# A change to a kernel

A Trainium2 kernel in raw Bass. Each change is traced through the code before it is run; then its result is given, and at the end why.

## The inputs

From the reference program:

~~~python
D_MODEL = 1024
BATCH = 1
SEQ = 256
DEPTH = 2
GRID_W = 64
CTX_LEN = 256
EPS = 1e-6
M_HEADS = 4
M_DH = D_MODEL // M_HEADS
M_WIDTH = M_HEADS * M_DH
M_CHUNK = 128
A_HEADS = 8
A_DH = D_MODEL // (2 * A_HEADS)
A_WIDTH = A_HEADS * 2 * A_DH
Q_BLOCK = 128
ROPE_BASE = 10000.0
H_WIDTH = D_MODEL
H_EMB = 33
H_FFN = 64
H_DECAY_MIN_PCT = 0.3
H_DECAY_MAX_PCT = 1.5
SHORT_CONV = 3
N_EXPERTS = 32
N_GROUPS = 4
TOPK_GROUPS = 1
TOP_K = 2
D_EXPERT = 512
MOE_BLOCK = 128
IN_SPLITS = (M_WIDTH, M_WIDTH, M_WIDTH, M_WIDTH, 4 * M_HEADS,
             A_WIDTH, A_WIDTH, A_WIDTH,
             H_WIDTH, H_WIDTH, H_WIDTH,
             3 * D_MODEL)
D_IN = sum(IN_SPLITS)
kernel_name = 'hybrid_mlstm_diffattn_hyena_moe_dit'
~~~

The reference program's inputs, by name, type and shape:

~~~text
x: float32 [1, 256, 1024]
c: float32 [1, 1024]
ctx: float32 [1, 256, 1024]
c_ctx: float32 [1024]
mod_w: float32 [2, 1024, 6144]
mod_b: float32 [2, 6144]
norm1_g: float32 [2, 1024]
norm2_g: float32 [2, 1024]
w_in: float32 [2, 1024, 13328]
merge_b: float32 [2, 3072]
m_conv_w: float32 [2, 3, 2048]
m_conv_b: float32 [2, 2048]
m_gate_b: float32 [2, 16]
m_norm_g: float32 [2, 256]
a_qnorm_g: float32 [2, 64]
a_knorm_g: float32 [2, 64]
a_lambda: float32 [2, 4, 64]
a_subln_g: float32 [2, 128]
h_conv_w: float32 [2, 3, 3072]
h_conv_b: float32 [2, 3072]
h_ffn_w1: float32 [2, 33, 64]
h_ffn_b1: float32 [2, 64]
h_ffn_w2: float32 [2, 64, 64]
h_ffn_b2: float32 [2, 64]
h_ffn_w3: float32 [2, 64, 2048]
h_freq: float32 [2, 64]
h_decay: float32 [2, 2048]
h_bias: float32 [2, 1024]
w_br_m: float32 [2, 1024, 1024]
w_br_a: float32 [2, 1024, 1024]
w_br_h: float32 [2, 1024, 1024]
w_out: float32 [2, 1024, 1024]
router_w: float32 [1024, 32]
router_b: float32 [32]
e_w1: float32 [2, 32, 1024, 512]
e_w3: float32 [2, 32, 1024, 512]
e_w2: float32 [2, 32, 512, 1024]
~~~

## The kernel

This version passes the check below. Parts that the changes do not touch are left out, as marked.

~~~python
import math
from contextlib import ExitStack, contextmanager
import numpy as np
import concourse.bass as bass
from concourse import mybir
P = 128
D = 1024
KC = D // P
SEQ = 256
NTOK = 2 * SEQ
DEPTH = 2
EPS = 1e-6
# ... lines 13 to 18 left out
SLOT = 128
# ... lines 20 to 31 left out
C_MCW, C_MCB = 40, 88
C_HCW, C_HCB, C_HBIAS = 104, 176, 200
C_QG, C_KG, C_SUB, C_MN = 208, 209, 210, 211
C_FREQ, C_FB1, C_FB2, C_GB = 213, 214, 215, 216
N_COLS = 217
SH1, SC1, G1, SH2, SC2, G2 = (8 * i for i in range(6))
# ... lines 38 to 77 left out
        self.A = A
@contextmanager
def stage(nc, *names):
    sems = [nc.alloc_semaphore(name) for name in names]
    yield sems
    for s in sems:
        nc.sync.sem_clear(s)
    nc.all_engine_barrier()
    for s in sems:
        nc.release_semaphore(s)
def accumulate(pe, out, lhs, rhs, n):
    for k in range(n):
        last = pe.matmul(out, lhs(k), rhs(k), start=(k == 0), stop=(k == n - 1))
    return last
# ... lines 92 to 96 left out
def remainder(v, lo, raw, hi):
    return v.tensor_tensor(lo, raw, hi.bitcast(F32), ALU.subtract)
def split_accumulate(pe, out, lhs, rhs, n, before=None):
# ... lines 100 to 105 left out
        last = pe.matmul(out, l_hi, r_lo, start=False, stop=(k == n - 1))
# ... lines 107 to 122 left out
def spans(l):
    return (0, 2) if l < DEPTH - 1 else (SEQ, 1)
# ... lines 125 to 137 left out
def load_constants(sp, K):
    constants = [(K.ident, K.A["d_ident"]), (K.group64, K.A["d_group64"]),
                 (K.rot, K.A["d_rot"]), (K.before, K.A["d_before"]), (K.iota, K.A["d_iota"]),
# ... lines 141 to 173 stand in the diff
            (K.f(181.25, H_FFN)[0:H_FFN, :], A["d_fw2"][l]), (K.f(181.5, 2), A["d_negt"]),
            (K.f(182, 2 * D)[0:H_FFN, :], A["d_fw3"][l]), (K.f(190, 2 * D), A["d_delta"][l]),
            (K.dft, A["d_dft"])]
def stage_norm_filter(nc, K, l):
    first = l == 0
    names = ("consts_in", "late_consts_in", "ones_set", "tanh_done", "silu_done", "modulated", "mod_step", "layer_done", "sin_in", "sin_done", "decay_done", "taps_made", "taps_summed", "rn_step",
             "spectra_done", "copied", "chain", "acts", "hidden", "padded", "x_squared", "x_summed", "meaned", "rooted", "rstd_done",
             "scaled", "h_done", "h_rounded", "h_split")
    with stage(nc, *names) as (consts_in, late_consts_in, ones_set, tanh_done, silu_done, modulated, mod_step, layer_done, sin_in, sin_done, decay_done, taps_made, taps_summed, rn_step,
# ... lines 183 to 185 left out
        zT, w1, w2, neg_t, w3, delta, _ = (dst for dst, _ in filter_consts(K, l))
        delta_step = 19 if first else 10
        total = K.ps[:, 7, :]
        rstd = K.f(198, NTOK)
# ... lines 190 to 205 left out
        def _(sp):
            if first:
                load_first(sp, K)
            for s in range(2):
                K.early.issue(sp, s, *hyena_tile(K, l, s, s))
            if first:
                load_constants(sp, K)
            else:
                K.early.hand_over(sp, 3, consts_in)
                sp.sem_inc(late_consts_in, 16)
            if first:
                K.first.wait(sp, 6)
            if not first:
                sp.wait_ge(consts_in, 16)
                sp.wait_ge(late_consts_in, 16)
        @block.tensor
        def _(pe):
# ... lines 223 to 231 left out
            else:
                pe.wait_ge(consts_in, 16)
# ... lines 234 to 255 left out
            pe.wait_ge(padded, 2)
# ... lines 257 to 274 left out
            pe.wait_ge(meaned, 1)
            for q in range(8):
                cs, ft, half = q // 4, q // 2 % 2, q % 2
# ... lines 278 to 282 left out
        def _(v):
            ch = Chain(v, chain)
            if first:
                v.memset(K.ones, 1.0).then_inc(ones_set, 1)
                v.memset(K.eps, EPS).then_inc(ones_set, 1)
# ... lines 288 to 367 left out
        def _(act):
# ... lines 369 to 387 left out
            for q in range(8):
                if q >= 2:
                    act.wait_ge(taps_made, q - 1)
                act.activation(decay[q % 2], delta[:, (q % 4) * 512:(q % 4) * 512 + 512], ACT.Exp,
                               scale=neg_t[:, q // 4:q // 4 + 1]).then_inc(decay_done, 1)
# ... lines 393 to 396 left out
            def shift(k):
                act.wait_ge(scaled, k + 1)
                for s in range(2):
                    t = slice(s * SEQ, s * SEQ + SEQ)
                    act.activation(raw[:, k, t], raw[:, k, t], ACT.Identity, scale=K.gain[:, l, 0, k, s:s + 1],
                                   bias=K.mod[:, 48 * l + SH1 + k, s:s + 1]).then_inc(h_done, 1)
# ... lines 403 to 413 left out
            for q in range(8):
                cs, ft, half = q // 4, q // 2 % 2, q % 2
# ... lines 416 to 420 left out
def stage_hyena(nc, K, l):
    t0, ns = spans(l)
    nt = ns * SEQ
    names = ("tile_in0", "tile_in1", "tile_used", "projected", "centred", "convolved", "z_ready", "z_turned",
             "z_copied", "analysed", "mixed", "synthesised", "descaled", "unit_out", "chain", "w_rounded", "w_split")
    with stage(nc, *names) as (tile_in0, tile_in1, tile_used, projected, centred, convolved, z_ready, z_turned,
# ... lines 427 to 450 left out
        def _(sp):
            def load(u, s):
                sp.dma_start(*hyena_tile(K, l, u, s)).then_inc(tile_in[s], 16)
            prefetch(sp, KC, load, lambda u: sp.wait_ge(w_split, u * 3 + 3), K.early, tile_in)
            for s in range(2):
                sp.wait_ge(w_split, (KC - 2 + s) * 3 + 3)
                K.early.issue(sp, s, *merge_tile(K, l, 2, s, s))
        @block.tensor
        def _(pe):
# ... lines 460 to 467 left out
            def turn(u, s):
                pe.wait_ge(z_ready, u + 1)
                pe.wait_ge(z_copied, u)
                for q in range(2 * ns):
                    last = pe.transpose(turned[:, q * P:q * P + P], z[s][:, q * P:q * P + P], K.ident)
                last.then_inc(z_turned, 1)
# ... lines 474 to 507 left out
        def _(act):
# ... lines 509 to 516 left out
            def unit(u, s, more=True):
                for j, out in enumerate((x0[s], x1, vv)):
# ... lines 519 to 524 left out
                    act.activation(out, projection(j, s), ACT.Identity, scale=K.cols[:, l, bass.ds(col, 1)],
                                   bias=K.cols[:, l, bass.ds(u + (C_HCB + 8 * j), 1)]).then_inc(centred, 1)
# ... lines 527 to 588 left out
def stage_merge(nc, K, l, branch, first):
    t0, ns = spans(l)
    nt = ns * SEQ
    order = {2: 0, 1: 1, 0: 2}[branch]
    with stage(nc, "tile_in0", "tile_in1", "cond_in", "cond_tanh", "cond_ready", "mod_in0", "mod_in1", "modulated", "mod_step", "first_rounded", "first_split", "w_rounded", "w_split", "y_rounded", "y_split", "projected", "tanh_done", "gated",
# ... lines 594 to 604 left out
        y_hi, y_lo = halves(K, 132, 148, KC * NTOK, KC)
# ... lines 606 to 735 left out
    t0, ns = spans(l)
    nt = ns * SEQ
    with stage(nc, "tile_in0", "tile_in1", "projected", "added", "squared", "summed", "w_rounded", "w_split", "y_rounded",
               "y_split") as (tile_in0, tile_in1, projected, added, squared, summed, w_rounded, w_split, y_rounded,
# ... lines 740 to 743 left out
        y_hi, y_lo = halves(K, 48, 152, KC * NTOK, KC)
        @block.sync
        def _(sp):
            def load(u, s):
                sp.dma_start(*out_tile(K, l, u, s)).then_inc(tile_in[s], 16)
            prefetch(sp, KC // 2, load, lambda u: sp.wait_ge(w_split, u + 1), K.early, tile_in)
            for dst, src in moe_consts(K, l):
                K.early.issue(sp, 3, dst, src)
            for n, (dst, src) in enumerate(expert_tiles(K, l, 0, 0)):
                K.early.issue(sp, n // 2, dst, src)
# ... lines 754 to 813 left out
    t0, ns = spans(l)
    nt = ns * SEQ
# ... lines 816 to 818 left out
    names = ("consts_in", "tile_in0", "tile_in1", "lam_step", "lam_sum", "q_projected", "k_projected", "v_projected",
             "squared", "v_copied", "summed", "rooted", "normed", "rotated", "roped", "scored", "maxed", "exped",
             "weighted", "turned", "copied", "mixed", "o_squared", "o_summed", "o_rooted", "unit_out", "chain", "acts",
             "q_split", "zeroed", "root_logs", "o_logs", "w_rounded", "w_split", "vt_copied", "v_turned")
# ... lines 823 to 850 left out
        def _(sp):
            sp.dma_start(rope, K.A["d_rope"]).then_inc(consts_in, 16)
            def load(u, s):
                sp.dma_start(*attention_tile(K, l, u, s)).then_inc(tile_in[s], 16)
            prefetch(sp, KC, load, lambda u: sp.wait_ge(w_split, u * 3 + 3), K.early, tile_in)
            for s in range(2):
                sp.wait_ge(w_split, (KC - 2 + s) * 3 + 3)
                K.early.issue(sp, s, *merge_tile(K, l, 1, s, s))
            sp.wait_ge(consts_in, 16)
# ... lines 860 to 869 left out
            def products(j, t, ks):
                w_hi, w_lo = W[(1, 2, 0)[j]]
                for k in ks:
                    out = K.ps[:, j, t:]
                    pe.matmul(out, w_hi[:, k, :], K.Hhi[:, k, t:], start=(k == 0), stop=False)
                    pe.matmul(out, w_lo[:, k, :], K.Hhi[:, k, t:], start=False, stop=False)
                    last = pe.matmul(out, w_hi[:, k, :], K.Hlo[:, k, t:], start=False, stop=(k == KC - 1))
                return last
# ... lines 878 to 910 left out
            def turn(u, n):
                pe.wait_ge(weighted, u * nq + n + 1)
                pe.wait_ge(copied, u * nq + n)
                for b in range(qtiles[n][1] // P):
                    last = pe.transpose(K.ps[:, 6, b * P:b * P + P], w[n % 2][:, b * P:b * P + P], K.ident)
                last.then_inc(turned, 1)
# ... lines 917 to 1141 left out
def stage_gates(nc, K, l):
    names = ("weights_in", "masks_in", "projected", "biased", "logged", "acts", "scanned", "turned", "spread", "copied",
             "w_rounded", "w_split")
    with stage(nc, *names) as (weights_in, masks_in, projected, biased, logged, acts, scanned, turned, spread,
# ... lines 1146 to 1152 left out
        B, A, M, E, zero = (K.f(114 + 2 * i, NTOK)[0:36, :] for i in range(5))
        M_all = K.f(118, NTOK)
        @block.sync
        def _(sp):
            for n in range(2):
                K.early.issue(sp, n, *mlstm_tile(K, l, n))
            sp.dma_start(sel, K.A["d_sel"]).then_inc(masks_in, 16)
            sp.dma_start(K.masks, K.A["d_masks"]).then_inc(masks_in, 16)
            K.early.hand_over(sp, 3, weights_in)
            sp.wait_ge(masks_in, 32)
# ... lines 1163 to 1181 left out
        def _(act):
            act.preload_act_table_set(LN_EXP)
            act.wait_ge(weights_in, 16)
            round_off(act, wg_hi, wg).then_inc(w_rounded, 1)
            act.wait_ge(biased, 3)
            act.activation(mag[64:100, :], mag[64:100, :], ACT.Exp, scale=-1.0).then_inc(acts, 1)
            act.wait_ge(acts, 1)
            act.activation(mag[64:100, :], mag[64:100, :], ACT.Ln, bias=1.0).then_inc(acts, 1)
            act.wait_ge(scanned, 9)
            act.activation(E, E, ACT.Exp, scale=-1.0).then_inc(acts, 1)
            for r in range(8):
                act.wait_ge(spread, r + 1)
                act.activation(K.neg_m[:, r, :], K.ps[:, 2 + r % 4, :], ACT.Copy).then_inc(copied, 1)
            act.wait_ge(copied, 8)
        @block.vector
        def _(v):
# ... lines 1198 to 1233 left out
            cols = K.ps[:, 1, 0:288].rearrange("p (j t r) -> p j t r", j=2, t=4)
            v.tensor_copy(K.gate_cols, cols).then_inc(logged, 1)
            v.wait_ge(logged, 5)
def stage_mlstm(nc, K, l):
    t0, ns = spans(l)
    nt = ns * SEQ
# ... lines 1240 to 1243 left out
    with stage(nc, *names) as (raw_in0, raw_in1, w_rounded, w_split, qk_projected, centred, tapped, tanhed, qk_ready, v_projected,
# ... lines 1245 to 1260 left out
        banks = [K.ps[:, 4, :], K.ps[:, 5, :], K.ps[:, 6, :], K.ps[:, 6, :]]
# ... lines 1262 to 1270 left out
        def _(sp):
            for n in range(2):
                K.early.hand_over(sp, n, raw_in[n])
            for n in range(2, TOTAL // 2):
                sp.wait_ge(w_split, 2 * n - 2)
                sp.dma_start(*mlstm_tile(K, l, n)).then_inc(raw_in[n % 2], 16)
# ... lines 1277 to 1332 left out
        def _(act):
# ... lines 1334 to 1343 left out
            def prepare(h):
                def centre(j):
# ... lines 1346 to 1349 left out
                    act.activation(qk[j][:, j % 2, first[j]:], K.ps[:, j, first[j]:], ACT.Identity,
                                   scale=K.cols[:, l, bass.ds(col, 1)],
                                   bias=K.cols[:, l, bass.ds(h * 2 + (C_MCB + 8 * (j // 2) + j % 2), 1)]).then_inc(centred, 1)
# ... lines 1353 to 1398 left out
        def _(v):
# ... lines 1400 to 1423 left out
            def weights(h):
# ... lines 1425 to 1441 left out
                for n in range(8):
# ... lines 1443 to 1449 left out
                    v.wait_ge(exped, h * 8 + (n + 1))
# ... lines 1451 to 1454 left out
            def outputs(h):
                for n, (t, d) in enumerate(outs):
# ... lines 1457 to 1467 left out
                    v.reciprocal(den[:, 2 * (n % 2) + 1:2 * (n % 2) + 2], dn).then_inc(den_step, 1)
                    v.wait_ge(den_step, c + 3)
                    r = den[:, 2 * (n % 2) + 1:2 * (n % 2) + 2]
                    if d == 0:
                        v.tensor_scalar(hs, bank[:, 0:256], r, None, ALU.mult).then_inc(normed, 1)
                    else:
                        v.wait_ge(normed, h * NO + n)
                        v.scalar_tensor_tensor(out=hs, in0=bank[:, 0:256], scalar=r, in1=hs, op0=ALU.mult,
                                               op1=ALU.add).then_inc(normed, 1)
# ... lines 1477 to 1485 left out
            v.wait_ge(normed, M_HEADS * NO)
def stage_mlstm_out(nc, K, l):
    t0, ns = spans(l)
    tiles = list(range(4 - 2 * ns, 4))
    nt = len(tiles)
    with stage(nc, "squared", "rooted", "root_step", "scaled", "turned", "unit_out") as (
            squared, rooted, root_step, scaled, turned, unit_out), nc.Block() as block:
        sums = K.f(104, 4 * nt).rearrange("p (t h) -> p t h", h=4)
        junk = K.f(105, 256)
        @block.sync
        def _(sp):
            for s in range(2):
                K.early.issue(sp, s, *merge_tile(K, l, 0, s, s))
        @block.scalar
        def _(act):
            for i, t in enumerate(tiles):
                for h in range(M_HEADS):
                    last = act.activation(junk, K.hs[:, t, h, :], ACT.Square, accum_out=sums[:, i, h:h + 1])
                    last.then_inc(squared, 1)
                    act.wait_ge(squared, i * M_HEADS + h + 1)
            act.wait_ge(root_step, 1)
            act.activation(sums, sums, ACT.Sqrt).then_inc(rooted, 1)
        @block.tensor
        def _(pe):
            for c in range(KC):
                pe.wait_ge(scaled, nt * (c // 2 + 1))
                if c >= 2:
                    pe.wait_ge(unit_out, c - 1)
                for i, t in enumerate(tiles):
                    last = pe.transpose(K.ps[:, c % 2, i * P:i * P + P], K.hs[:, t, c // 2, c % 2 * P:c % 2 * P + P], K.ident)
                last.then_inc(turned, 1)
        @block.vector
        def _(v):
            v.wait_ge(squared, nt * M_HEADS)
            v.tensor_scalar(sums, sums, 1.0 / M_DH, EPS, ALU.mult, ALU.add).then_inc(root_step, 1)
            v.wait_ge(rooted, 1)
            v.reciprocal(sums, sums).then_inc(root_step, 1)
            v.wait_ge(root_step, 2)
            for h in range(M_HEADS):
                for i, t in enumerate(tiles):
                    v.tensor_scalar(K.hs[:, t, h, :], K.hs[:, t, h, :], sums[:, i, h:h + 1], None, ALU.mult).then_inc(scaled, 1)
# ... lines 1527 to 1542 left out
def stage_moe(nc, K, l):
    t0, ns = spans(l)
    nt = ns * SEQ
    T = nt // P
    A = TOP_K * nt
# ... lines 1548 to 1566 stand in the diff
        gg = [K.f(24 + 2 * s, 4 * S) for s in range(2)]
        th = [K.f(28 + 2 * s, 4 * S) for s in range(2)]
        xs = K.f(32, KC * (A + SLOT)).rearrange("p (k t) -> p k t", k=KC)
        ys = K.f(68, KC * (A + SLOT)).rearrange("p (k t) -> p k t", k=KC)
        dest = K.route[:, 0:2 * T].rearrange("p (t j) -> p t j", j=2)
        wsel = K.route[:, 8:8 + 2 * T].rearrange("p (t j) -> p t j", j=2)
# ... lines 1573 to 1585 left out
        def down_products(pe, s, bank):
            g = gg[s].rearrange("p (f t) -> p f t", f=4)
            for d in range(KC):
                last = accumulate(pe, K.ps[:, bank + d // 4, d % 4 * S:d % 4 * S + S], lambda f: w2[s][:, f, d * P:d * P + P],
                                  lambda f: g[:, f, :], 4)
            return last
        def outputs_of(bank):
# ... lines 1593 to 1600 stand in the diff
            top8 = K.f(190, T * 4 * 8).rearrange("p (t g n) -> p t g n", g=4, n=8)
            g4 = K.f(190.5, T * 4).rearrange("p (t g) -> p t g", g=4)
            g4b = K.f(190.625, T * 4).rearrange("p (t g) -> p t g", g=4)
# ... lines 1604 to 1612 left out
            def _(sp):
                K.early.hand_over(sp, 3, consts_in)
                K.early.hand_over(sp, 0, raw_in0)
                for p in range(1, 4):
                    sp.sem_inc(raw_in[p], 16)
                K.early.hand_over(sp, 1, w2_in0)
# ... lines 1619 to 1636 stand in the diff
                    for j in range(i + 1):
                        last = pe.matmul(K.ps[:, 3, i * 32:i * 32 + 32], K.before if j == i else K.ones, both[:, j, :],
                                         start=(j == 0), stop=(j == i))
                last = accumulate(pe, K.ps[:, 3, T * 32:T * 32 + 32], lambda j: K.ones, lambda j: both[:, j, :], T)
                last.then_inc(counted, 1)
                pe.wait_ge(starts_ready, 1)
# ... lines 1643 to 1663 stand in the diff
                    act.activation(xs[:, d, c * 512:c * 512 + 512], K.ps[:, 4 + n % 4, :], ACT.Copy).then_inc(gathered, 1)
                act.wait_ge(gathered, KC * A // 512)
            @block.vector
            def _(v):
                ch = Chain(v, chain)
# ... lines 1669 to 1674 stand in the diff
                v.wait_ge(exped, 1)
                do(v.tensor_scalar(s_, s_, 1.0, None, ALU.add))
                do(v.reciprocal(s_, s_))
                do(v.tensor_tensor(sbias, s_, rb.rearrange("p (a e) -> p a e", a=1).to_broadcast([P, T, 32]), ALU.add))
# ... lines 1679 to 1699 left out
                for j, o in enumerate((first, second)):
                    ch.then(v.tensor_tensor(o, io, i2[:, :, j:j + 1].to_broadcast([P, T, 32]), ALU.is_equal))
                ch.wait()
                v.tensor_tensor(both, first, second, ALU.add).then_inc(routed, 1)
                for j, o in enumerate((first, second)):
                    do(v.tensor_tensor(prod, o, s_, ALU.mult))
                    do(v.tensor_reduce(wsel[:, :, j:j + 1], prod, AX.X, ALU.add))
# ... lines 1707 to 1712 stand in the diff
                do(v.tensor_tensor(start, cum, cnt, ALU.subtract))
                do(v.tensor_tensor(destt, K.ps[:, 3, 0:T * 32].rearrange("p (t e) -> p t e", e=32),
                                   start.rearrange("p (a e) -> p a e", a=1).to_broadcast([P, T, 32]), ALU.add))
# ... lines 1716 to 1725 stand in the diff
                do(v.tensor_tensor_scan(cumb, nb, zero32, 0.0, ALU.add, ALU.add))
                do(v.tensor_tensor(ovr, cumb, nb, ALU.subtract))
                do(v.scalar_tensor_tensor(out=ovr, in0=ovr, scalar=-float(S), in1=start, op0=ALU.mult, op1=ALU.add))
                do(v.tensor_scalar(le, cumb, K.pidx, None, ALU.is_le))
                do(v.tensor_reduce(eb[:, 0:1], le, AX.X, ALU.add))
                do(v.tensor_scalar(eb[:, 0:1], eb[:, 0:1], float(N_EXP - 1), None, ALU.min))
# ... lines 1732 to 1736 left out
                do(v.tensor_tensor(eb[:, 3:4], cumb[:, N_EXP - 1:N_EXP], K.pidx, ALU.is_gt))
                do(v.tensor_tensor(eb[:, 1:2], eb[:, 1:2], eb[:, 3:4], ALU.mult))
                v.tensor_scalar(eb[:, 1:2], eb[:, 1:2], float(A), None, ALU.add).then_inc(starts_ready, 1)
                do(v.tensor_copy(ints[:, START:START + 32], start[0:1, :]))
                do(v.tensor_copy(ints[:, OVER_N:OVER_N + 1], cumb[0:1, N_EXP - 1:N_EXP]))
# ... lines 1742 to 1748 stand in the diff
            def _(sp):
                n = number(sp)
                with sp.Fori(0, n_over) as b:
                    with sp.If(n > b):
                        e = sp.value_load(ints[0:1, bass.ds(b + OVER_E, 1)], min_val=0, max_val=N_EXP - 1)
                        sp.wait_ge(o_down, b)
                        for dst, src in expert_tiles(K, l, e, 1):
                            sp.dma_start(dst, src).then_inc(o_in, 16)
# ... lines 1757 to 1772 left out
            def _(pe):
                n = number(pe)
                with pe.Fori(0, n_over) as b:
                    with pe.If(n > b):
                        pe.wait_ge(o_in, b * 48 + 48)
                        pe.wait_ge(o_taken, b + 1)
                        up_products(pe, 1, 2).then_inc(o_up, 1)
                        pe.wait_ge(o_gated, b + 1)
                        pe.wait_ge(o_out, b)
                        down_products(pe, 1, 6).then_inc(o_down, 1)
            @block.scalar
            def _(act):
                n = number(act)
                with act.Fori(0, n_over) as b:
                    with act.If(n > b):
                        r = act.value_load(ints[0:1, bass.ds(b + OVER_S, 1)], min_val=0, max_val=A)
                        act.wait_ge(o_up, b + 1)
                        act.wait_ge(o_gated, b)
                        act.activation(th[1], K.ps[:, 2, 0:4 * S], ACT.Tanh, scale=0.5).then_inc(o_tanh, 1)
                        act.wait_ge(o_down, b + 1)
                        act.activation(ys[:, :, bass.ds(r, S)].rearrange("p (b k) t -> p b k t", b=2), outputs_of(6), ACT.Copy).then_inc(o_out, 1)
        if ns == 2:
            with nc.Block() as block:
# ... lines 1796 to 1829 left out
                def _(pe):
# ... lines 1831 to 1843 left out
                    def turn(e):
                        pe.wait_ge(gated, e + 1)
                        for f in range(4):
                            last = pe.transpose(K.ps[:, 2, f * P:f * P + P], g[:, f * P:f * P + P], K.ident)
                        last.then_inc(g_turned, 1)
# ... lines 1849 to 1936 left out
        else:
            with nc.Block() as block:
# ... lines 1939 to 1973 left out
                def _(pe):
# ... lines 1975 to 1987 left out
                    def turn(e):
                        pe.wait_ge(gated, e + 1)
                        for f in range(4):
                            last = pe.transpose(K.ps[:, 2, f * P:f * P + P], g[:, f * P:f * P + P], K.ident)
                        last.then_inc(g_turned, 1)
# ... lines 1993 to 2000 left out
                    pe.wait_ge(padded, 2)
# ... lines 2002 to 2013 left out
                def _(act):
                    act.preload_act_table(ACT.Exp)
                    def round_(e, i, free=True):
# ... lines 2017 to 2020 left out
                        act.activation(w_hi[i], pair_of(i), ACT.Copy).then_inc(w_rounded, 1)
                    def take(e):
                        r = act.value_load(ints[0:1, bass.ds(e + START, 1)], min_val=0, max_val=A)
                        act.activation(x2[:, :, 0, :], xs[:, :, bass.ds(r, S)], ACT.Copy).then_inc(x_rounded, 1)
                    def step(e, s, first=False, more=True):
# ... lines 2026 to 2031 left out
                        act.activation(low, K.ps[S:2 * S, 0:2, :], ACT.Copy).then_inc(half_copied, 1)
# ... lines 2033 to 2035 left out
                        act.activation(tanh, u[:, 0, :], ACT.Tanh, scale=0.5).then_inc(tanh_done, 1)
# ... lines 2037 to 2041 left out
                        act.activation(gT[:, :, 0:S], K.ps[:, 2, :].rearrange("p (f t) -> p f t", f=4)[:, :, 0:S], ACT.Copy).then_inc(g_copied, 1)
# ... lines 2043 to 2045 left out
                    def store(e, s):
                        r = act.value_load(ints[0:1, bass.ds(e + START, 1)], min_val=0, max_val=A)
                        act.wait_ge(down_done, e + 1)
                        act.activation(ys[:, :, bass.ds(r, S)].rearrange("p (b k) t -> p b k t", b=2),
                                       K.ps[:, 4 + 2 * s:6 + 2 * s, :].rearrange("p b (k t) -> p b k t", k=4)[:, :, :, 0:S],
                                       ACT.Copy).then_inc(stored, 1)
# ... lines 2052 to 2062 left out
                def _(v):
                    def rest(e, i):
                        v.wait_ge(w_rounded, e * GR + (i + 1))
                        v.tensor_tensor(w_lo[i], pair_of(i), w_hi[i].bitcast(F32), ALU.subtract).then_inc(w_split, 1)
                    def take(e):
                        r = v.value_load(ints[0:1, bass.ds(e + START, 1)], min_val=0, max_val=A)
                        v.wait_ge(x_rounded, e + 1)
                        v.tensor_tensor(x2[:, :, 1, :], xs[:, :, bass.ds(r, S)], x2[:, :, 0, :].bitcast(F32), ALU.subtract).then_inc(x_split, 1)
# ... lines 2071 to 2090 left out
                    v.memset(gT, 0.0).then_inc(padded, 1)
                    v.memset(u_all, 0.0).then_inc(padded, 1)
                    v.wait_ge(padded, 2)
# ... lines 2094 to 2096 left out
                    step(0, 0, first=True)
                    with v.Fori(0, N_EXP // 2 - 1) as i:
                        for s in range(1, 3):
# ... lines 2100 to 2165 stand in the diff
        def _(sp):
            sp.dma_start(K.A["outT"], K.X[:, :, SEQ:]).then_inc(result_out, 16)
            sp.wait_ge(result_out, 16)
def build(nc, A):
    K = Core(A)
    with ExitStack() as ctx:
        sb = lambda n, s, d=F32: ctx.enter_context(nc.sbuf_tensor(n, s, d))
        arena_at = -(-nc.sbuf_base // 32) * 32
        low, high = sb("low_arena", [P, CUT * 256]), sb("high_arena", [P, (200 - CUT) * 256])
        rounded = {}
        def place(kib, n):
            at = int(kib * 256)
            assert at + n <= CUT * 256 or at >= CUT * 256, (kib, n)
            return low[:, at:at + n] if at < CUT * 256 else high[:, at - CUT * 256:at - CUT * 256 + n]
# ... lines 2180 to 2183 left out
        K.f, K.r = place, rounded_at
        K.i = lambda kib, n: place(kib, n).bitcast(I32)
        K.ring = lambda s, n=3072: place(64 + 12 * s, n)
        chunked = lambda kib: K.f(kib, KC * NTOK).rearrange("p (k t) -> p k t", k=KC)
        K.X, K.H, K.Y, K.YB = chunked(0), chunked(16), chunked(32), chunked(48)
        K.dft = K.f(172, 4 * 2 * SEQ).rearrange("p (c t n) -> p c t n", c=4, t=2)
        K.spec = K.f(180, 2 * 2 * D).rearrange("p (c f n) -> p c f n", c=2, f=2)
        K.neg_m = K.f(132, 8 * NTOK).rearrange("p (r t) -> p r t", r=8)
        K.gate_cols = K.f(148, 2 * 4 * 36).rearrange("p (j t r) -> p j t r", j=2, t=4)
        K.masks = K.f(150, 2 * 2 * SEQ).rearrange("p (d b t) -> p d b t", d=2, b=2)
        K.hs = K.f(154, 4 * D).rearrange("p (t h c) -> p t h c", t=4, h=M_HEADS)
        K.og = K.YB
        K.Hhi, K.Hlo = (K.r(kib, KC * NTOK).rearrange("p (k t) -> p k t", k=KC) for kib in (16, 88))
        ident = sb("ident", [P, P]); K.ident = ident[:, :]
        ones = sb("ones", [P, P]); K.ones = ones[:, :]
        group64 = sb("group64", [P, P]); K.group64 = group64[:, :]
        rot = sb("rot", [P, P]); K.rot = rot[:, :]
        before = sb("before", [P, P]); K.before = before[:, :]
        iota = sb("iota", [P, 32]); K.iota = iota[:, :]
        cols = sb("cols", [P, DEPTH * N_COLS]); K.cols = cols[:, :].rearrange("p (l n) -> p l n", l=DEPTH)
        mod = sb("mod", [P, DEPTH * 48 * 2]); K.mod = mod[:, :].rearrange("p (j s) -> p j s", s=2)
        gain = sb("gain", [P, DEPTH * 2 * KC * 2]); K.gain = gain[:, :].rearrange("p (l h k s) -> p l h k s", l=DEPTH, h=2, s=2)
# ... lines 2206 to 2209 left out
        pidx = sb("pidx", [P, 1]); K.pidx = pidx[:, :]
# ... lines 2211 to 2213 left out
        ps = ctx.enter_context(nc.psum_tensor("ps", [P, 8, 512], F32))
        K.ps = ps[:, :, :]
        K.early = Early(nc, 4)
        K.first = Transfers(nc, "first_in", 10)
        for l in range(DEPTH):
# ... lines 2219 to 2223 left out
            stage_gates(nc, K, l)
            stage_mlstm(nc, K, l)
# ... lines 2226 to 2232 stand in the diff
def tables():
    f = np.float32
    t = np.arange(SEQ)
# ... lines 2236 to 2262 left out
    s_, t_ = np.arange(SEQ).reshape(2, P).T[:, :, None], t[None, None, :]
# ... lines 2264 to 2270 left out
def lay_out(inp):
    g = {k: np.asarray(v) for k, v in inp.items()}
    f = np.float32
    A = {"d_" + k: v for k, v in tables().items()}
# ... lines 2275 to 2282 left out
    cols = np.zeros((DEPTH, P, N_COLS), f)
# ... lines 2284 to 2329 left out
        A[name] = g[name].reshape(DEPTH, N_EXP, chunks, P, -1).transpose(0, 1, 3, 2, 4).reshape(DEPTH, N_EXP, P, -1)
# ... lines 2331 to 2344 left out
~~~

## The check

Each version is built for the chip and then run in the instruction-level simulator with its race detector on. The run must end, and the outputs must be finite and agree with the reference within bounds. A version can fail by a data race, a semaphore race, a deadlock, NaN or inf, wrong values, a read of memory that it has not written, or a refusal by the build. The simulator fills memory that was never written with NaN and refuses most reads of bytes that still belong to an earlier tile.

## Change 1, to the kernel above

~~~diff
--- before.py
+++ after.py
@@ -141,33 +141,6 @@
                  (K.lam4, K.A["d_lam4"]), (K.pidx, K.A["d_pidx"])]
     for dst, src in constants:
         K.first.issue(sp, 6, dst, src)
-def stage_norm2(nc, K, l):
-    half = 1
-    t0, ns = spans(l)
-    nt = ns * SEQ
-    with stage(nc, "meaned", "rooted", "rstd_done", "scaled", "normed") as (
-            meaned, rooted, rstd_done, scaled, normed), nc.Block() as block:
-        total = K.ps[:, 4, t0:NTOK]
-        rstd = K.f(198, NTOK)[:, t0:NTOK]
-        @block.scalar
-        def _(act):
-            act.wait_ge(meaned, 1)
-            act.activation(rstd, rstd, ACT.Sqrt).then_inc(rooted, 1)
-            for k in range(KC):
-                act.wait_ge(scaled, k + 1)
-                for s in range(2 - ns, 2):
-                    t = slice(s * SEQ, s * SEQ + SEQ)
-                    act.activation(K.H[:, k, t], K.H[:, k, t], ACT.Identity, scale=K.gain[:, l, half, k, s:s + 1],
-                                   bias=K.mod[:, 48 * l + SH2 + k, s:s + 1]).then_inc(normed, 1)
-            act.wait_ge(normed, KC * ns)
-        @block.vector
-        def _(v):
-            v.tensor_scalar(rstd, total, 1.0 / D, EPS, ALU.mult, ALU.add).then_inc(meaned, 1)
-            v.wait_ge(rooted, 1)
-            v.reciprocal(rstd, rstd).then_inc(rstd_done, 1)
-            v.wait_ge(rstd_done, 1)
-            for k in range(KC):
-                v.tensor_tensor(K.H[:, k, t0:], K.X[:, k, t0:], rstd, ALU.mult).then_inc(scaled, 1)
 def filter_consts(K, l):
     A = K.A
     return [(K.f(180, SEQ)[0:H_EMB, :], A["d_zT"]), (K.f(181, H_FFN)[0:H_EMB, :], A["d_fw1"][l]),
@@ -1548,19 +1521,19 @@
     SC = A // P
     S = SLOT if ns == 2 else SLOT // 2
     n_over = (A - 1) // S
-    names = ("consts_in", "w2_in0", "w2_in1", "logits", "exped", "routed", "counted", "h_turned",
+    names = ("meaned", "rooted", "rstd_done", "scaled", "normed", "h_split", "slots_ready", "rows_made", "rows_copied", "diags", "w_ready", "pt_ready", "y_rounded", "y_split", "consts_in", "w2_in0", "w2_in1", "logits", "exped", "routed", "counted", "h_turned",
              "h_copied", "onehot", "gathered", "sorted_", "starts_turned", "starts_ready",
              "o_in", "o_taken", "o_up", "o_tanh", "o_gated", "o_down", "o_out", "o_chain",
              "raw_in0", "raw_in1", "raw_in2", "raw_in3", "w_rounded", "w_split", "w_used", "x_rounded", "x_split",
              "tanh_done", "gate_step", "gated", "g_turned", "g_copied", "down_done", "stored", "half_copied", "summed",
              "padded",
-             "spread", "pt_turned", "pt_copied", "y_turned", "y_copied", "combined", "added", "combine_step", "chain")
-    with stage(nc, *names) as (consts_in, w2_in0, w2_in1, logits, exped, routed, counted, h_turned,
+             "y_turned", "combined", "added", "combine_step", "chain")
+    with stage(nc, *names) as (meaned, rooted, rstd_done, scaled, normed, h_split, slots_ready, rows_made, rows_copied, diags, w_ready, pt_ready, y_rounded, y_split, consts_in, w2_in0, w2_in1, logits, exped, routed, counted, h_turned,
                                h_copied, onehot, gathered, sorted_, starts_turned, starts_ready,
                                o_in, o_taken, o_up, o_tanh, o_gated, o_down, o_out, o_chain,
                                raw_in0, raw_in1, raw_in2, raw_in3, w_rounded, w_split, w_used, x_rounded, x_split,
                                tanh_done, gate_step, gated, g_turned, g_copied, down_done, stored, half_copied, summed,
-                               padded, spread, pt_turned, pt_copied, y_turned, y_copied, combined, added, combine_step, chain):
+                               padded, y_turned, combined, added, combine_step, chain):
         raw_in, w2_in = [raw_in0, raw_in1, raw_in2, raw_in3], [w2_in0, w2_in1]
         w1, w3, w2 = ([expert_tiles(K, l, 0, s)[i][0] for s in range(2)] for i in range(3))
         xg = [K.f(16 + 4 * s, KC * S).rearrange("p (k t) -> p k t", k=KC) for s in range(2)]
@@ -1593,8 +1566,12 @@
             return K.ps[:, bank:bank + 2, 0:4 * S].rearrange("p b (k t) -> p b k t", k=4)
         with nc.Block() as block:
             sb3 = lambda kib, n=32: K.f(kib, T * n).rearrange("p (t e) -> p t e", e=n)
-            htok = K.f(152, T * D).rearrange("p (t d) -> p t d", t=T)
-            oh = K.f(168, T * A).rearrange("p (t n) -> p t n", t=T)
+            total = K.ps[:, 4, t0:NTOK]
+            rstd = K.f(198, NTOK)[:, t0:NTOK]
+            h_hi, h_lo = (K.r(kib, T * D).rearrange("p (t d) -> p t d", t=T) for kib in (152, 70))
+            oh = K.r(168, T * A).rearrange("p (t n) -> p t n", t=T)
+            turn_bank = lambda n: K.ps[:, n % 3, :]
+            place = lambda n: (n // 2, slice(n % 2 * 512, n % 2 * 512 + 512))
             rw, rb, slot_iota = (dst for dst, _ in moe_consts(K, l))
             s_, sbias, s2, first, second, both = (sb3(185.5 + 0.5 * i) for i in range(1, 7))
             prod, destt = sb3(189), sb3(189.5)
@@ -1619,18 +1596,20 @@
             @block.tensor
             def _(pe):
                 pe.wait_ge(consts_in, 16)
-                for i in range(T):
-                    t = slice(t0 + i * P, t0 + i * P + P)
-                    last = accumulate(pe, K.ps[:, 0, i * 32:i * 32 + 32], lambda k: K.H[:, k, t], lambda k: rw[:, k, :], KC)
+                for k in range(KC):
+                    pe.wait_ge(normed, (k + 1) * ns)
+                    for i in range(T):
+                        last = pe.matmul(K.ps[:, 4 + i, 0:32], K.H[:, k, t0 + i * P:t0 + i * P + P], rw[:, k, :],
+                                         start=(k == 0), stop=(k == KC - 1))
                 last.then_inc(logits, 1)
                 for i in range(T):
                     for hf in range(2):
                         n = 2 * i + hf
-                        if n >= 2:
-                            pe.wait_ge(h_copied, n - 1)
+                        if n >= 3:
+                            pe.wait_ge(h_split, n - 2)
                         for c in range(4):
                             k = 4 * hf + c
-                            last = pe.transpose(K.ps[:, 1 + n % 2, c * P:c * P + P], K.H[:, k, t0 + i * P:t0 + i * P + P], K.ident)
+                            last = pe.transpose(turn_bank(n)[:, c * P:c * P + P], K.H[:, k, t0 + i * P:t0 + i * P + P], K.ident)
                         last.then_inc(h_turned, 1)
                 pe.wait_ge(routed, 1)
                 for i in range(T):
@@ -1643,21 +1622,31 @@
                 for j in range(2):
                     last = pe.transpose(K.ps[0:1, 0, 128 + j * P:256 + j * P], eb[:, j:j + 1], K.ident)
                 last.then_inc(starts_turned, 1)
-                pe.wait_ge(h_copied, 2 * T)
-                pe.wait_ge(onehot, T)
+                pe.wait_ge(h_split, 2 * T)
                 for n in range(KC * A // 512):
                     d, c = n % KC, n // KC
+                    if d == 0:
+                        pe.wait_ge(onehot, (c + 1) * T)
                     if n >= 4:
                         pe.wait_ge(gathered, n - 3)
-                    accumulate(pe, K.ps[:, 4 + n % 4, :], lambda i: htok[:, i, d * P:d * P + P],
-                               lambda i: oh[:, i, c * 512:c * 512 + 512], T).then_inc(sorted_, 1)
+                    accumulate(pe, K.ps[:, 4 + n % 4, :], lambda q: (h_hi, h_lo)[q % 2][:, q // 2, d * P:d * P + P],
+                               lambda q: oh[:, q // 2, c * 512:c * 512 + 512], 2 * T).then_inc(sorted_, 1)
             @block.scalar
             def _(act):
+                act.wait_ge(meaned, 1)
+                act.activation(rstd, rstd, ACT.Sqrt).then_inc(rooted, 1)
+                for k in range(KC):
+                    act.wait_ge(scaled, k + 1)
+                    for s in range(2 - ns, 2):
+                        t = slice(s * SEQ, s * SEQ + SEQ)
+                        act.activation(K.H[:, k, t], K.H[:, k, t], ACT.Identity, scale=K.gain[:, l, 1, k, s:s + 1],
+                                       bias=K.mod[:, 48 * l + SH2 + k, s:s + 1]).then_inc(normed, 1)
                 act.wait_ge(logits, 1)
-                act.activation(s_, K.ps[:, 0, 0:T * 32].rearrange("p (t e) -> p t e", e=32), ACT.Exp, scale=-1.0).then_inc(exped, 1)
+                act.activation(s_, K.ps[:, 4:4 + T, 0:32], ACT.Exp, scale=-1.0).then_inc(exped, 1)
                 for n in range(2 * T):
                     act.wait_ge(h_turned, n + 1)
-                    act.activation(htok[:, n // 2, n % 2 * 512:n % 2 * 512 + 512], K.ps[:, 1 + n % 2, :], ACT.Copy).then_inc(h_copied, 1)
+                    i, d = place(n)
+                    act.activation(h_hi[:, i, d], turn_bank(n), ACT.Copy).then_inc(h_copied, 1)
                 for n in range(KC * A // 512):
                     d, c = n % KC, n // KC
                     act.wait_ge(sorted_, n + 1)
@@ -1669,6 +1658,12 @@
                 def do(ins):
                     ch.then(ins)
                     ch.wait()
+                v.tensor_scalar(rstd, total, 1.0 / D, EPS, ALU.mult, ALU.add).then_inc(meaned, 1)
+                v.wait_ge(rooted, 1)
+                v.reciprocal(rstd, rstd).then_inc(rstd_done, 1)
+                v.wait_ge(rstd_done, 1)
+                for k in range(KC):
+                    v.tensor_tensor(K.H[:, k, t0:], K.X[:, k, t0:], rstd, ALU.mult).then_inc(scaled, 1)
                 do(v.memset(zero32, 0.0))
                 do(v.memset(xs[:, :, A:], 0.0))
                 v.wait_ge(consts_in, 16)
@@ -1707,6 +1702,10 @@
                 do(v.tensor_tensor(wsum.rearrange("p (t a) -> p t a", a=1), wsel[:, :, 0:1], wsel[:, :, 1:2], ALU.add))
                 do(v.reciprocal(wsum, wsum))
                 do(v.tensor_tensor(wsel, wsel, wsum.rearrange("p (t a) -> p t a", a=1).to_broadcast([P, T, 2]), ALU.mult))
+                for n in range(2 * T):
+                    v.wait_ge(h_copied, n + 1)
+                    i, d = place(n)
+                    remainder(v, h_lo[:, i, d], turn_bank(n), h_hi[:, i, d]).then_inc(h_split, 1)
                 v.wait_ge(counted, 1)
                 do(v.tensor_copy(cnt, K.ps[:, 3, T * 32:T * 32 + 32]))
                 do(v.tensor_tensor_scan(cum, cnt, zero32, 0.0, ALU.add, ALU.add))
@@ -1716,10 +1715,12 @@
                 for j, o in enumerate((first, second)):
                     do(v.tensor_tensor(prod, o, destt, ALU.mult))
                     do(v.tensor_reduce(dest[:, :, j:j + 1], prod, AX.X, ALU.add))
-                for i in range(T):
-                    do(v.tensor_scalar(oh[:, i, :], slot_iota, dest[:, i, 0:1], None, ALU.is_equal))
-                    v.scalar_tensor_tensor(out=oh[:, i, :], in0=slot_iota, scalar=dest[:, i, 1:2], in1=oh[:, i, :],
-                                           op0=ALU.is_equal, op1=ALU.add).then_inc(onehot, 1)
+                for c in range(A // 512):
+                    at = slice(c * 512, c * 512 + 512)
+                    for i in range(T):
+                        do(v.tensor_scalar(oh[:, i, at], slot_iota[:, at], dest[:, i, 0:1], None, ALU.is_equal))
+                        v.scalar_tensor_tensor(out=oh[:, i, at], in0=slot_iota[:, at], scalar=dest[:, i, 1:2], in1=oh[:, i, at].bitcast(F32),
+                                               op0=ALU.is_equal, op1=ALU.add).then_inc(onehot, 1)
                 do(v.tensor_scalar(nb, cnt, float(S), None, ALU.is_gt))
                 for j in range(2, -(-nt // S)):
                     do(v.scalar_tensor_tensor(out=nb, in0=cnt, scalar=float(S * j), in1=nb, op0=ALU.is_gt, op1=ALU.add))
@@ -1742,7 +1743,7 @@
                 v.wait_ge(starts_turned, 1)
                 do(v.tensor_copy(ints[:, OVER_E:OVER_E + 16], K.ps[0:1, 0, P:P + 16]))
                 do(v.tensor_copy(ints[:, OVER_S:OVER_S + 16], K.ps[0:1, 0, 2 * P:2 * P + 16]))
-                v.wait_ge(onehot, T)
+                v.wait_ge(onehot, T * A // 512)
         with nc.Block() as block:
             number = lambda eng: eng.value_load(ints[0:1, OVER_N:OVER_N + 1], min_val=0, max_val=n_over)
             @block.sync
@@ -2100,66 +2101,96 @@
                             step(i * 2 + s, s % 2)
                     step(N_EXP - 1, 1, more=False)
         with nc.Block() as block:
-            ytok = K.f(104, SC * D).rearrange("p (c d) -> p c d", c=SC)
-            pt = K.f(136, SC * nt).rearrange("p (c t) -> p c t", c=SC)
-            pw = K.f(152, T * A).rearrange("p (t n) -> p t n", t=T)
-            half = K.f(168, A)
-            slot_iota = K.f(32, A)
+            y_hi, y_lo = (K.r(kib, SC * D).rearrange("p (c d) -> p c d", c=SC) for kib in (104, 136))
+            pt = K.r(32, SC * nt).rearrange("p (c t) -> p c t", c=SC)
+            rows = K.f(48, 4 * nt).rearrange("p (r t) -> p r t", r=4)
+            diag = K.f(56, 4 * nt).rearrange("p (r t n) -> p r t n", r=4, t=T)
+            slot_of, w_first, w_second, w_slot = (K.f(64 + 0.25 * n, SC) for n in range(4))
+            junk = [K.f(66 + 2 * n, nt) for n in range(2)]
+            banks = 6
             @block.sync
             def _(sp):
-                sp.dma_start(slot_iota, K.A["d_slots"][:, 0:A]).then_inc(consts_in, 16)
                 if l + 1 < DEPTH:
                     for dst, src in filter_consts(K, l + 1):
                         K.early.issue(sp, 3, dst, src)
             @block.vector
             def _(v):
-                v.wait_ge(consts_in, 32)
-                for i in range(T):
-                    if i >= 1:
-                        v.wait_ge(spread, i)
-                    for j, out in enumerate((pw[:, i, :], half)):
-                        v.tensor_scalar(out, slot_iota, dest[:, i, j:j + 1], wsel[:, i, j:j + 1], ALU.is_equal,
-                                        ALU.mult).then_inc(combine_step, 1)
-                    v.wait_ge(combine_step, 2 * i + 2)
-                    v.tensor_tensor(pw[:, i, :], pw[:, i, :], half, ALU.add).then_inc(spread, 1)
+                for c in range(SC):
+                    v.tensor_scalar(slot_of[:, c:c + 1], K.pidx, float(c * P), None, ALU.add).then_inc(slots_ready, 1)
+                for r, cols in enumerate((dest[:, :, 0:1], dest[:, :, 1:2], wsel[:, :, 0:1], wsel[:, :, 1:2])):
+                    v.tensor_tensor(diag[:, r], K.ident.rearrange("p (a n) -> p a n", a=1).to_broadcast([P, T, P]), cols.to_broadcast([P, T, P]),
+                                    ALU.mult).then_inc(diags, 1)
+                v.wait_ge(slots_ready, SC)
+                v.wait_ge(rows_copied, 4)
+                def weigh(c):
+                    v.wait_ge(w_ready, c)
+                    for j, w in enumerate((w_first, w_second)):
+                        v.scalar_tensor_tensor(out=junk[j], in0=rows[:, j, :], scalar=slot_of[:, c:c + 1], in1=rows[:, 2 + j, :], op0=ALU.is_equal,
+                                               op1=ALU.mult, accum_out=w[:, c:c + 1]).then_inc(combine_step, 1)
+                    v.wait_ge(combine_step, 3 * c + 2)
+                    v.tensor_tensor(w_slot[:, c:c + 1], w_first[:, c:c + 1], w_second[:, c:c + 1], ALU.add).then_inc(w_ready, 1)
+                def place(c):
+                    v.tensor_scalar(pt[:, c, :], rows[:, 0, :], slot_of[:, c:c + 1], None, ALU.is_equal).then_inc(combine_step, 1)
+                    v.wait_ge(combine_step, 3 * c + 3)
+                    v.scalar_tensor_tensor(out=pt[:, c, :], in0=rows[:, 1, :], scalar=slot_of[:, c:c + 1], in1=pt[:, c, :].bitcast(F32),
+                                           op0=ALU.is_equal, op1=ALU.add).then_inc(pt_ready, 1)
+                for c in range(SC):
+                    weigh(c)
+                    place(c)
+                    for n in (2 * c, 2 * c + 1):
+                        at = slice(n % 2 * 512, n % 2 * 512 + 512)
+                        v.wait_ge(y_rounded, n + 1)
+                        v.scalar_tensor_tensor(out=y_lo[:, c, at], in0=K.ps[:, n % 2, :], scalar=w_slot[:, c:c + 1], in1=y_hi[:, c, at].bitcast(F32),
+                                               op0=ALU.mult, op1=ALU.subtract).then_inc(y_split, 1)
                 for d in range(KC):
                     v.wait_ge(combined, d + 1)
                     for q in range(2 - ns, 2):
-                        v.scalar_tensor_tensor(out=K.X[:, d, q * SEQ:q * SEQ + SEQ], in0=K.ps[:, 4 + d % 4, q * SEQ - t0:q * SEQ - t0 + SEQ],
+                        v.scalar_tensor_tensor(out=K.X[:, d, q * SEQ:q * SEQ + SEQ], in0=K.ps[:, 2 + d % banks, q * SEQ - t0:q * SEQ - t0 + SEQ],
                                                scalar=K.mod[:, 48 * l + G2 + d, q:q + 1], in1=K.X[:, d, q * SEQ:q * SEQ + SEQ],
                                                op0=ALU.mult, op1=ALU.add).then_inc(added, 1)
                 v.wait_ge(added, KC * ns)
             @block.tensor
             def _(pe):
-                for n in range(2 * SC):
-                    c, hf = n // 2, n % 2
-                    if n >= 2:
-                        pe.wait_ge(y_copied, n - 1)
-                    for k in range(4):
-                        last = pe.transpose(K.ps[:, n % 2, k * P:k * P + P], ys[:, 4 * hf + k, c * P:c * P + P], K.ident)
-                    last.then_inc(y_turned, 1)
-                pe.wait_ge(spread, T)
+                for r in range(4):
+                    pe.wait_ge(diags, r + 1)
+                    pe.matmul(K.ps[:, 2 + r, 0:nt], K.ones, diag[:, r].rearrange("p t n -> p (t n)"), start=True, stop=True).then_inc(rows_made, 1)
+                def turn(c):
+                    for hf in range(2):
+                        n = 2 * c + hf
+                        if n >= 2:
+                            pe.wait_ge(y_split, n - 1)
+                        for k in range(4):
+                            last = pe.transpose(K.ps[:, n % 2, k * P:k * P + P], ys[:, 4 * hf + k, c * P:c * P + P], K.ident)
+                        last.then_inc(y_turned, 1)
+                def products(c, d):
+                    out = K.ps[:, 2 + d % banks, 0:nt]
+                    for n, y in enumerate((y_hi, y_lo)):
+                        last = pe.matmul(out, y[:, c, d * P:d * P + P], pt[:, c, :], start=(c == n == 0), stop=(c == SC - 1 and n == 1))
+                    if c == SC - 1:
+                        last.then_inc(combined, 1)
+                turn(0)
+                pe.wait_ge(rows_copied, 4)
                 for c in range(SC):
-                    if c >= 2:
-                        pe.wait_ge(pt_copied, c - 1)
-                    for i in range(T):
-                        last = pe.transpose(K.ps[:, 2 + c % 2, i * P:i * P + P], pw[:, i, c * P:c * P + P], K.ident)
-                    last.then_inc(pt_turned, 1)
-                pe.wait_ge(y_copied, 2 * SC)
-                pe.wait_ge(pt_copied, SC)
-                for d in range(KC):
-                    if d >= 4:
-                        pe.wait_ge(added, (d - 3) * ns)
-                    accumulate(pe, K.ps[:, 4 + d % 4, 0:nt], lambda c: ytok[:, c, d * P:d * P + P], lambda c: pt[:, c, :],
-                               SC).then_inc(combined, 1)
+                    if c + 1 < SC:
+                        turn(c + 1)
+                    pe.wait_ge(pt_ready, c + 1)
+                    pe.wait_ge(y_split, 2 * c + 2)
+                    for d in range(banks):
+                        products(c, d)
+                for d in range(banks, KC):
+                    pe.wait_ge(added, (d - banks + 1) * ns)
+                    for c in range(SC):
+                        products(c, d)
             @block.scalar
             def _(act):
+                for r in range(4):
+                    act.wait_ge(rows_made, r + 1)
+                    act.activation(rows[:, r, :], K.ps[:, 2 + r, 0:nt], ACT.Copy).then_inc(rows_copied, 1)
                 for n in range(2 * SC):
                     act.wait_ge(y_turned, n + 1)
-                    act.activation(ytok[:, n // 2, n % 2 * 512:n % 2 * 512 + 512], K.ps[:, n % 2, :], ACT.Copy).then_inc(y_copied, 1)
-                for c in range(SC):
-                    act.wait_ge(pt_turned, c + 1)
-                    act.activation(pt[:, c, :], K.ps[:, 2 + c % 2, 0:nt], ACT.Copy).then_inc(pt_copied, 1)
+                    act.wait_ge(w_ready, n // 2 + 1)
+                    act.activation(y_hi[:, n // 2, n % 2 * 512:n % 2 * 512 + 512], K.ps[:, n % 2, :], ACT.Copy,
+                                   scale=w_slot[:, n // 2:n // 2 + 1]).then_inc(y_rounded, 1)
 def stage_result(nc, K):
     with stage(nc, "result_out") as (result_out,), nc.Block() as block:
         @block.sync
@@ -2226,7 +2257,6 @@
             stage_mlstm_out(nc, K, l)
             stage_merge(nc, K, l, 0, first=False)
             stage_out(nc, K, l)
-            stage_norm2(nc, K, l)
             stage_moe(nc, K, l)
         stage_result(nc, K)
     return K
~~~

### Trace

1. Hunks in order.
- Hunk 1 removes stage_norm2 (bank 4 `total`, `rstd` at 198 KiB, semaphores meaned to normed).
- Hunk 2 renames the semaphores of stage_moe: norm, `h_split`, `slots_ready`, `rows_made`, `rows_copied`, `diags`, `w_ready`, `pt_ready`, `y_rounded` and `y_split` come in; `spread`, `pt_*` and the copy semaphores go.
- Hunk 3 sets `h_hi`/`h_lo` at 152 and 70 KiB, makes `oh` rounded at 168, and adds `turn_bank` = n % 3.
- Hunk 4 (tensor) moves logits to banks 4.., transposes to banks 0 to 2, and gates gathers on `onehot` per column half.
- Hunks 5 to 8 move the norm into scalar and vector, and add the `h_split` loop and the split `onehot` loop.
- Hunk 9 makes the final wait T*A//512.
- Hunk 10 rewrites the combine block: `y_hi`, `y_lo`, `pt`, `rows`, `diag`, `slot_of`, weights, `junk`, banks 0 to 7.
- Hunk 11 drops the stage_norm2 call.

2. Sizes. For ns = 2, nt = 512, T = 4, A = 1024, SC = 8. For ns = 1, nt = 256, T = 2, A = 512, SC = 4. One KiB holds 256 floats.

3. Norm chain. Does a logits matmul overwrite bank 4 before `total` is read? Vector reads `total` and increments `meaned`; scalar waits for it and increments `rooted`; vector then gives `scaled`, and scalar `normed`. Tensor waits `normed >= (k + 1) * ns`; at k=0 that is 2, at k=7 it is 16, the full count. The path closes at `pe.wait_ge(normed, (k + 1) * ns)`. The later transposes of `K.H` inherit the wait for 16.

4. Logits. The k loop is outside the i loop, so T groups are open at once. Each has its own bank 4+i, and `first_mm` clears bits per bank, as the Trainium skill's PSUM page states, so none disturbs another. Scalar reads `K.ps[:, 4:4 + T, 0:32]` after `logits`. Gather matmuls into banks 4 to 7 start after `onehot`, which vector issues after `exped`.

5. Transposes. At n=3 tensor waits `h_split >= 1`, freeing bank 0; at n=7, `h_split >= 5`, freeing bank 1 of n=4. Is there a cycle? The printed vector lines before that loop need `exped`, given after the logits, and the loop needs `h_copied`, which follows `h_turned`. Turns 0 to 2 need no split, so trip 0 can finish and release turn 3. `counted` is waited on only after the loop. Lines 1679 to 1699 are left out. Bank 0 is reused for the `eb` transposes after `starts_ready`, which lies behind all the splits.

6. `h_lo`: T*D = 4096 floats = 16 KiB, at 70 to 86. `xs` is 8*(1024+128) = 9216 floats = 36 KiB, at 32 to 68; `ys` has the same size, at 68 to 104. `h_lo` lies inside `ys`, but `ys` is first written in the later expert blocks, as far as printed. Gather writes go to `xs`, disjoint from it. `h_hi` at 152 to 168 replaces `htok` exactly. The remainder has one PSUM input, which is legal for VectorE.

7. One-hot counts. For A=1024 there are 2*T = 8 increments; tensor waits 4 at c=0 and 8 at c=1. The final wait is 4*1024//512 = 8. For A=512, T=2, it is 2. The counts agree.

8. Combine block map for ns=2: `pt` 32 to 48, `rows` 48 to 56, `diag` 56 to 64, the four small arrays from 64 to below 65, `y_hi` 104 to 136, `y_lo` 136 to 168. `junk` is `K.f(66 + 2 * n, nt)`: junk[0] at 66 to 68, junk[1] at 68 to 70. `ys` begins at 68. Its row k=0 holds 1152 floats, 68 to 72.5 KiB, so junk[1] covers exactly `ys[:, 0, 0:512]`. For ns=1 junk[1] is 68 to 69, covering `ys[:, 0, 0:256]`.

9. Is that part of `ys` dead by then? Tensor's `turn(0)` reads `ys[:, 4 * hf + k, c * P:c * P + P]` with hf=0, k=0, c=0: `ys[:, 0, 0:128]`. Turns 1 to 3 read slots 128 to 511 of the same row. It is live expert output.

10. Does anything order the write after the reads? Vector's `weigh(0)` waits `slots_ready` 8, `rows_copied` 4 and `w_ready` 0. `rows_copied` follows scalar's copies of the four `rows_made` matmuls, which stand before `turn(0)` on tensor. No increment from `turn(0)` is in that chain. `y_turned` goes only to scalar, and vector first waits for `y_rounded` after `weigh(0)` and `place(0)`. So the j=1 write of junk[1] and the transpose read of `ys[:, 0, 0:128]` are unordered. The opposite order has no wait either.

11. Later trips. `turn(1)` at n=2 waits `y_split >= 1`, which comes after `weigh(0)`, so it certainly reads the product of rows instead of expert output. Its read is also unordered with `weigh(1)`'s write, because `weigh(1)` needs only `w_ready` 1 after vector's own trip 0. Wrong values would follow as well: columns 0 to 127 of D for slots 128 to 511.

12. Remaining counts. `combine_step` rises by 2 in weigh and 1 in place: waits of 2 and 3 at c=0, 23 and 24 at c=7. Row matmuls use banks 2 to 5, and products there wait `rows_copied` 4. Turn n >= 2 waits `y_split` n-1, freeing its bank. Products d=6 and 7 reuse banks 2 and 3 after `added` reaches ns and 2*ns. `start=(c == n == 0)` is true once per bank. `turn(c + 1)` before `pt_ready` makes no cycle, as vector's trip c needs only turn c. The removed `consts_in` wait for 32 goes with its removed DMA; `K.pidx` and `K.ident` are constants loaded long before.

13. Weighing. The first fault met is junk[1] over the first 2 KiB of `ys`: a vector write and a tensor read with no semaphore path between them, already at c=0 of layer 0. The corrupted reads from `turn(1)` on would give wrong outputs too, but the race stands earlier and does not depend on the schedule. The forecast is a data race in the combine block; the norm and gather parts look sound.

Verdict before the run: it fails with a data race (chance of passing: 4 in 100).

### Result

The version failed with a data race.

~~~text
RaceCondition: Single-core race (core 0)
WRITE(low_arena) without proper synchronization with prior op READ(low_arena) which is PE instruction #7184, but this WRITE is only synchronized with PE instructions through #7183.
Prior Instruction I-9889 :  PE Matmult out=[dt.float32@ps_set:[[4096, 128], [1, 128]]] in=[dt.float32@ident_set:[[128, 128], [1, 128]], dt.float32@low_arena_set+17408:[[26624, 128], [1, 128]]] start_tensor_calc=True stop_tensor_calc=True is_transpose=True tile_size=(128, 128) tile_position=(0, 0) 
Current Instruction I-9760 : DVE TensorScalarPtr out=[dt.float32@low_arena_set+17408:[[26624, 128], [1, 512]], dt.float32@low_arena_set+16512:[[26624, 128], [1, 1]]] in=[dt.float32@low_arena_set+12800:[[26624, 128], [1, 512]], dt.float32@low_arena_set+16384:[[26624, 128], [1, 1]], dt.float32@low_arena_set+13824:[[26624, 128], [1, 512]]] op0=AluOpType.is_equal reverse0=False op1=AluOpType.mult reverse1=False apply_transpose=False is_tensor_scalar_addr=False is_scalar_tensor_tensor=True is_tensor_tensor_scan=False negate_second_output=False  update:S[combine_step]++1
~~~

## Trying a fix

Steps 8 to 10 found it: the DVE write at offset 17408 (68 KiB) is `junk[1]`, and PE #7184 is the first transpose of `turn(0)`, reading `ys`. A repair needs bytes outside `ys`; 168 to 172 KiB, formerly `half`, lie free between `y_lo` and `K.dft`.

~~~diff
--- before.py
+++ after.py
@@ -2107,5 +2107,5 @@
             diag = K.f(56, 4 * nt).rearrange("p (r t n) -> p r t n", r=4, t=T)
             slot_of, w_first, w_second, w_slot = (K.f(64 + 0.25 * n, SC) for n in range(4))
-            junk = [K.f(66 + 2 * n, nt) for n in range(2)]
+            junk = [K.f(168 + 2 * n, nt) for n in range(2)]
             banks = 6
             @block.sync
~~~

Both scratch rows leave `ys`, so the vector write and the transpose share no bytes. For ns=2 they end at 172 KiB, where `K.dft` begins; `y_lo` ends at 168, and the prefetch of `filter_consts` starts at 172. The earlier `half` was written there in the same block. A later fault hidden by the first, in the new products or in layer 1, is the remaining risk; the counts recounted for both layers agree. Chance of passing: 87 in 100.

The patched version passed the check.

The run confirms for the simulator, not for a chip, that moving `junk` ends the race and that the rest holds in both layers. The patch cures the fault: the overwrite is gone, no wait is added and nothing is given up. "Both scratch rows leave `ys`" is false: only `junk[1]` lay there; `junk[0]` ended at 68. A wait for `turn(0)` alone would not do, as `turn(1)` still reads those slots.

## Why change 1 failed

The rule is the checker's: one engine's write must be synchronized with another engine's prior reads of the same bytes. Before the change vector's scratch was `pw` and `half`, from 152 to 172 KiB, outside `ys`, so it needed no wait on these transposes.

On a chip the values would be wrong too (not run). The Trainium skill's overview page calls unsynced concurrent access to the same memory a real hazard. Besides, `turn(1)` reads overwritten slots on every schedule.

The trace in hindsight. The trace's forecast was right, and steps 8 to 10 decided it.

Step 12 is false in one count: "`start=(c == n == 0)` is true once per bank". With `banks = 6` and d up to 7, d=0 and d=6 share bank 2 and d=1 and d=7 share bank 3, so it is true twice there. The `added` wait keeps those groups apart, so nothing follows. Step 1 puts one line in the wrong hunk: the gathers' wait on `onehot` per column half is in hunk 5, not hunk 4, and nothing follows from that either. Step 1 also says that the copy semaphores go; of these only `pt_copied` and `y_copied` go, while `h_copied`, `g_copied` and `half_copied` stay.

Step 5 noted that lines 1679 to 1699 are left out. The patched version, which differs only in `junk`, settles the doubts about the norm chain, bank rotation and `h_lo` for the check. The second fault, step 11's overwritten slots, is absent there.

To carry over. When a rewritten block adds scratch at hand-picked arena offsets, lay each range, in KiB for the largest shape, against every buffer still to be read; where two overlap, check that a wait or a barrier places the buffer's last reader before the first scratch write.
